# A change to a kernel

A Trainium2 kernel in Tile. Each change is traced through the code before it is run; then its result is given, and at the end why.

## The inputs

From the reference program:

~~~python
D_MODEL = 1024
BATCH = 1
SEQ = 512
DEPTH = 2
N_MIXERS = 2
N_A = (DEPTH + 1) // 2
N_B = DEPTH // 2
MLA_HEADS = 16
MLA_Q_RANK = 512
MLA_KV_RANK = 256
MLA_NOPE = 64
MLA_ROPE = 32
MLA_V = 64
MLA_IN = MLA_Q_RANK + MLA_KV_RANK + MLA_ROPE
DSA_HEADS = 16
DSA_KV_HEADS = 4
DSA_GROUP = DSA_HEADS // DSA_KV_HEADS
DSA_HEAD_DIM = 64
IDX_HEADS = 8
IDX_DIM = 64
TOPK_MAX = 256
DSA_IN = (DSA_HEADS * DSA_HEAD_DIM + 2 * DSA_KV_HEADS * DSA_HEAD_DIM
          + IDX_HEADS * IDX_DIM + IDX_DIM + IDX_HEADS)
MEM_LEN = 256
XA_HEADS = 4
XA_HEAD_DIM = D_MODEL // XA_HEADS
FFN_HIDDEN = -(-8 * D_MODEL // (3 * 256)) * 256
REL_BUCKETS = 32
REL_MAX_DIST = 128
Q_BLOCK = 128
ROPE_BASE = 10000.0
LN_EPS = 1e-5
RMS_EPS = 1e-6
ALPHA = (2 * DEPTH) ** 0.25
BETA = (8 * DEPTH) ** -0.25
kernel_name = "hybrid_mla_dsa_deepnorm_block"
gather_rows = jax.vmap(lambda table, idx: table[idx])
_drawn_inputs = setup_inputs
def setup_inputs(seed: int = 0) -> dict:
    key = jax.random.key(seed)
    ks = jax.random.split(key, 24)
    f32 = jnp.float32
    def w(k, shape, fan_in, scale=1.0):
        return jax.random.normal(k, shape, f32) * (fan_in ** -0.5) * scale
    x = jax.random.normal(ks[0], (BATCH, SEQ, D_MODEL), f32)
    mem = jax.random.normal(ks[1], (BATCH, MEM_LEN, D_MODEL), f32)
    offset = jax.random.randint(ks[2], (BATCH, 1), 0, 1024, dtype=jnp.int32)
    positions = (offset + jnp.arange(SEQ, dtype=jnp.int32)[None, :]).astype(jnp.int32)
    rel_bias = jax.random.normal(ks[3], (REL_BUCKETS, DSA_HEADS), f32) * 0.5
    return {
        "x": x,
        "mem": mem,
        "positions": positions,
        "rel_bias": rel_bias,
        "mla_w_in": w(ks[4], (N_A, D_MODEL, MLA_IN), D_MODEL),
        "mla_q_norm": 1.0 + 0.01 * jax.random.normal(ks[5], (N_A, MLA_Q_RANK), f32),
        "mla_w_uq": w(ks[6], (N_A, MLA_Q_RANK, MLA_HEADS * (MLA_NOPE + MLA_ROPE)), MLA_Q_RANK),
        "mla_kv_norm": 1.0 + 0.01 * jax.random.normal(ks[7], (N_A, MLA_KV_RANK), f32),
        "mla_w_ukv": w(ks[8], (N_A, MLA_KV_RANK, MLA_HEADS * (MLA_NOPE + MLA_V)), MLA_KV_RANK),
        "mla_w_o": w(ks[9], (N_A, MLA_HEADS * MLA_V, D_MODEL), MLA_HEADS * MLA_V, BETA),
        "dsa_w_in": w(ks[10], (N_B, D_MODEL, DSA_IN), D_MODEL),
        "dsa_w_o": w(ks[11], (N_B, DSA_HEADS * DSA_HEAD_DIM, D_MODEL), DSA_HEADS * DSA_HEAD_DIM, BETA),
        "xa_w_q": w(ks[12], (DEPTH, D_MODEL, D_MODEL), D_MODEL),
        "xa_w_kv": w(ks[13], (DEPTH, D_MODEL, 2 * D_MODEL), D_MODEL),
        "xa_w_o": w(ks[14], (DEPTH, D_MODEL, D_MODEL), D_MODEL, BETA),
        "ffn_w_in": w(ks[15], (DEPTH, D_MODEL, 2 * FFN_HIDDEN), D_MODEL),
        "ffn_w_down": w(ks[16], (DEPTH, FFN_HIDDEN, D_MODEL), FFN_HIDDEN, BETA),
        "ln_g": 1.0 + 0.01 * jax.random.normal(ks[17], (DEPTH, 3, D_MODEL), f32),
        "ln_b": 0.01 * jax.random.normal(ks[18], (DEPTH, 3, D_MODEL), f32),
    }
def setup_inputs(seed=0):
    import zlib
    import numpy as np
    out = dict(_drawn_inputs(seed))
    spreads = {}
    factors = {'mla_q_norm': 8.0, 'mla_kv_norm': 8.0}
    for name, (base, spread) in spreads.items():
        noise = np.random.default_rng([zlib.crc32(name.encode()), seed]).standard_normal(out[name].shape)
        drawn = base * np.exp(spread * noise) if base else spread * noise
        out[name] = __import__('jax').numpy.asarray(drawn.astype(out[name].dtype))
    for name, factor in factors.items():
        out[name] = (out[name] * factor).astype(out[name].dtype)
    return out
~~~

## The kernel

This version passes the check below. Parts that the changes do not touch are left out, as marked.

~~~python
import math
from contextlib import ExitStack
import numpy as np
import concourse.bass as bass
import concourse.tile as tile
from concourse import mybir
from concourse.masks import make_identity
from concourse._compat import with_exitstack
F32 = mybir.dt.float32
FR = mybir.dt.float32r
I32 = mybir.dt.int32
AF = mybir.ActivationFunctionType
ALU = mybir.AluOpType
AX = mybir.AxisListType
PSUM = bass.MemoryType.PSUM
DRAM = bass.MemoryType.DRAM
P = 128
S = 512
D = 1024
NT = S // P
NK = D // P
MEM = 256
FFN = 2816
NJ = FFN // P
FFN_GROUPS = ((0, 4), (4, 8), (8, 12), (12, 16), (16, 22))
NG = len(FFN_GROUPS) - 1
FS = FFN_GROUPS[NG][0] * P
ALPHA = 4.0 ** 0.25
LN_EPS = 1e-5
RMS_EPS = 1e-6
BIG = 2.0 ** 100
TOPK = 128
GW = 640
WARM = 8
INV_FREQ = [1.0, 0.5623413324356079, 0.3162277638912201, 0.17782793939113617,
            0.10000000149011612, 0.05623413249850273, 0.03162277489900589, 0.017782794311642647,
            0.009999999776482582, 0.005623413249850273, 0.003162277629598975, 0.0017782794311642647,
            0.0010000000474974513, 0.000562341301701963, 0.0003162277571391314, 0.00017782794020604342]
BUCKET_LO = [0, 1, 2, 3, 4, 5, 6, 7, 8, 9, 10, 11, 12, 13, 14, 15, 16, 19, 21, 24, 27, 31, 35, 40,
             46, 52, 59, 67, 77, 87, 99, 113]
def _constants():
    c = np.zeros((P, 8), np.float32)
    r = np.arange(P)
    c[:, 0] = np.array(INV_FREQ, np.float32)[r % 16]
    sw = (r >= 64) & (r % 32 < 16)
    c[sw, 0] *= -1.0
    c[:64, 1] = 0.25
    c[:64, 2] = np.pi / 2
    lo = np.array(BUCKET_LO, np.float32)
    hi = np.concatenate([lo[1:], [np.float32(3e38)]])
    lo[0] = -3e38
    c[:, 3] = lo[r % 32]
    c[:, 4] = hi[r % 32]
    d = 511.0 - np.arange(GW)
    oh = ((d[None] >= lo[:, None]) & (d[None] < hi[:, None])).astype(np.float32)
    return c, oh
@with_exitstack
def tile_hybrid_mla_dsa_deepnorm_block(ctx: ExitStack, tc: tile.TileContext, A: dict, out: bass.AP):
    nc = tc.nc
    cp = ctx.enter_context(tc.tile_pool(name="cp", bufs=1))
    wp = ctx.enter_context(tc.tile_pool(name="wp", bufs=5))
    tp = ctx.enter_context(tc.tile_pool(name="tp", bufs=2))
    pp = ctx.enter_context(tc.tile_pool(name="pp", bufs=4, space=PSUM))
    dp = ctx.enter_context(tc.tile_pool(name="dp", bufs=1, space=DRAM))
    uid = [0]
    def nm(s):
        uid[0] += 1
        return f"{s}_{uid[0]}"
    def t2(dt=F32, shape=(P, 512)):
        return tp.tile(list(shape), dt, tag="t2", name=nm("t2"), bufs=39)
    def t8(dt=FR, shape=(P, 4, 512)):
        return tp.tile(list(shape), dt, tag="t8", name=nm("t8"), bufs=9)
    def small(n=1):
        return tp.tile([P, n], F32, tag="sm", name=nm("sm"), bufs=32)
    def bank(tag, shape=(P, 512)):
        return pp.tile(list(shape), F32, tag=tag, name=nm("ps"))
    def split(h, l, src, eng=None):
        nc.scalar.copy(h, src)
        (eng or nc.vector).tensor_tensor(l, src, h.bitcast(F32), op=ALU.subtract)
    def split_pe(h, l, ps):
        nc.scalar.copy(h, ps)
        nc.tensor.matmul(ps, identn, h, start=False, stop=True, skip_group_check=True)
        nc.scalar.copy(l, ps)
    def chunk(src, shape, eng=None):
        n = int(np.prod(shape[1:]))
        raw = wp.tile([P, 1024], F32, tag="raw", name=nm("raw"), bufs=3)
        nc.sync.dma_start(raw[:, :n], src)
        h = wp.tile([P, 1024], FR, tag="wh", name=nm("wh"))
        l = wp.tile([P, 1024], FR, tag="wl", name=nm("wl"))
        split(h[:, :n], l[:, :n], raw[:, :n], eng)
        if len(shape) == 2:
            return h[:, :n], l[:, :n]
        k = shape[1]
        return (h[:, :n].rearrange("p (k m) -> p k m", k=k), l[:, :n].rearrange("p (k m) -> p k m", k=k))
    def mm3(ps, st, mv, start, stop, more=False):
        nc.tensor.matmul(ps, st[0], mv[0], start=start, stop=False, skip_group_check=more)
        nc.tensor.matmul(ps, st[0], mv[1], start=False, stop=False, skip_group_check=more)
        nc.tensor.matmul(ps, st[1], mv[0], start=False, stop=stop, skip_group_check=more)
    ident = cp.tile([P, P], F32, name="ident")
    make_identity(nc, ident)
    warm = pp.tile([P, 512], F32, tag="b", name="warm")
    for _ in range(WARM):
        nc.tensor.matmul(warm[:, 0:P], ident, ident, start=True, stop=True)
    identr = cp.tile([P, P], FR, name="identr")
    nc.vector.tensor_copy(identr, ident)
    identn = cp.tile([P, P], FR, name="identn")
    nc.vector.tensor_scalar(identn, ident, -1.0, None, op0=ALU.mult)
    mask = t2()
    nc.gpsimd.memset(mask, 0.0)
    nc.gpsimd.affine_select(out=mask[:, 384:512], in_=mask[:, 384:512], pattern=[[-1, 128]],
                            compare_op=ALU.is_ge, fill=-BIG, base=0, channel_multiplier=1)
    cst = cp.tile([P, 8], F32, name="cst")
    mhalf = cp.tile([P, 1], F32, name="mhalf")
    nc.gpsimd.memset(mhalf, -0.5)
    X = [None, None]
    def x_of(tt):
        return X[tt // 2][:, tt % 2]
    def load_x(src):
        for i in range(2):
            X[i] = t8(F32, (P, 2, D))
            nc.sync.dma_start(X[i], src[2 * P * i:2 * P * i + 2 * P, :].rearrange("(t p) d -> p t d", p=P))
    xsp = dp.tile([S, D], F32, name="xsp")
    scr = dp.tile([5, 16, P, GW], F32, name="scr")
    vscr = dp.tile([16, GW], F32, name="vscr")
    flag = cp.tile([1, 1], I32, name="flag")
    ones = cp.tile([P, 1], F32, name="ones")
    nc.gpsimd.memset(ones, 1.0)
    def hi_lo(src, rows, cols):
        res = []
        for op, arg in ((ALU.arith_shift_right, 16), (ALU.bitwise_and, 0xFFFF)):
            i_ = t2(I32)
            f_ = t2()
            nc.vector.tensor_scalar(i_[:rows, :cols], src, arg, None, op0=op)
            nc.vector.tensor_copy(f_[:rows, :cols], i_[:rows, :cols])
            res.append(f_)
        return res
    raw_x = [t8(F32) for _ in range(2)]
    raw_w = [wp.tile([P, 4, 256], F32, tag="raw", name=nm("raw"), bufs=3) for _ in range(2)]
    xr = A["xT"].rearrange("c p (k t) -> c p k t", k=2)
    wr = A["w_ckv"].rearrange("c p (k m) -> c p k m", k=4)
    for i in range(2):
        nc.sync.dma_start(raw_x[0][:, i], xr[0, :, i])
        nc.scalar.dma_start(raw_w[0][:, 2 * i:2 * i + 2], wr[0, :, 2 * i:2 * i + 2])
    nc.sync.dma_start(raw_x[0][:, 2:4], xr[1])
    nc.scalar.dma_start(raw_w[1], wr[1])
    nc.sync.dma_start(raw_x[1][:, 0:2], xr[2])
    nc.sync.dma_start(raw_x[1][:, 2:4], xr[3])
    NR, NC = 73, 7
    def general_bias():
        yield
        pn = t2(I32)
        for i in range(2):
            nc.sync.dma_start(pn[:NR, NC * i:NC * i + NC], A["positions"][0, i:i + NR * NC].rearrange("(p c) -> p c", c=NC))
        fh, fl = hi_lo(pn[:NR, :2 * NC], NR, 2 * NC)
        dd = t2()
        for f_, o in ((fh, 0), (fl, NC)):
            nc.vector.tensor_tensor(dd[:NR, o:o + NC], f_[:NR, NC:2 * NC], f_[:NR, 0:NC], op=ALU.subtract)
        nc.vector.scalar_tensor_tensor(dd[:NR, 0:NC], dd[:NR, 0:NC], 65536.0, dd[:NR, NC:2 * NC], op0=ALU.mult, op1=ALU.add)
        nc.vector.tensor_scalar(dd[:NR, 0:NC], dd[:NR, 0:NC], 1.0, None, op0=ALU.not_equal)
        fm = small()
        nc.vector.tensor_reduce(fm[:NR], dd[:NR, 0:NC], axis=AX.X, op=ALU.max)
        yield
        pf = bank("a")
        nc.tensor.matmul(pf[0:1, 0:1], fm[:NR], ones[:NR], start=True, stop=True)
        fc = small()
        nc.vector.tensor_scalar(fc[0:1], pf[0:1, 0:1], 0.5, None, op0=ALU.is_gt)
        nc.vector.tensor_copy(flag, fc[0:1])
        yield
        g = nc.gpsimd
        r = nc.values_load(flag[0:1, 0:1], engines=(mybir.EngineType.Pool,), min_val=0, max_val=1)
        with tc.If(r != 0):
            pk_, pq_ = t2(I32), tp.tile([P, NT], I32, tag="sm", name=nm("sm"), bufs=32)
            g.dma_start(pk_, A["positions"].broadcast_to((P, S)))
            for qt in range(NT):
                g.dma_start(pq_[:, qt:qt + 1], A["positions"][0, P * qt:P * qt + P].rearrange("(p c) -> p c", c=1))
# ... lines 176 to 178 left out
            for src, n, h_, l_ in ((pk_, S, kh, kl), (pq_, NT, qh, ql)):
                g.tensor_copy(h_[:, :n], src.bitcast(mybir.dt.int16).rearrange("p (k two) -> p k two", two=2)[:, :n, 1])
                g.tensor_copy(l_[:, :n], src.bitcast(mybir.dt.uint16).rearrange("p (k two) -> p k two", two=2)[:, :n, 0])
            g.tensor_scalar(rel, rel, 8.0, None, op0=ALU.mult)
            de = t2(F32, (P, 4, P))
# ... lines 184 to 187 left out
            for qt in range(NT):
                c0 = 127 + 384 - 128 * qt
                for kb in range(qt + 1):
# ... lines 191 to 196 left out
                    for b in range(32):
                        now, nxt = ge[b % 2], ge[(b + 1) % 2]
                        if b < 31:
                            g.tensor_scalar(nxt, d, float(BUCKET_LO[b + 1]), None, op0=ALU.is_ge)
                            g.tensor_tensor(now, now, nxt, op=ALU.subtract)
                        for c in range(4):
                            dst = acc[c] if b == 0 else tmp
                            g.tensor_tensor(dst, now.unsqueeze(1).broadcast_to((P, 4, P)),
                                            relv[:, b, 4 * c:4 * c + 4].unsqueeze(2).broadcast_to((P, 4, P)), op=ALU.mult)
                            if b:
                                g.tensor_tensor(acc[c], acc[c], tmp, op=ALU.add)
                    for c in range(4):
                        g.dma_start(scr[1 + qt, 4 * c:4 * c + 4, :, c0 + P * kb:c0 + P * kb + P].rearrange("h p k -> p h k"),
                                    acc[c])
        yield
    def bias_table():
        relb = t2()
        nc.sync.dma_start(relb[0:32, 0:16], A["rel_bias"])
        cols = ((0, 512), (512, GW))
        ohs = [t2() for _ in cols]
        for oh, (lo, hi) in zip(ohs, cols):
            nc.sync.dma_start(oh[0:32, 0:hi - lo], A["onehot"][:, lo:hi])
        yield
        for oh, (lo, hi) in zip(ohs, cols):
            pb = bank("a")
            nc.tensor.matmul(pb[0:16, 0:hi - lo], relb[0:32, 0:16], oh[0:32, 0:hi - lo], start=True, stop=True)
            vb = t2()
            nc.scalar.mul(vb[0:16, 0:hi - lo], pb[0:16, 0:hi - lo], 8.0)
            nc.sync.dma_start(vscr[:, lo:hi], vb[0:16, 0:hi - lo])
        yield
    def bias_rows(h):
        dst = scr[0, h]
        nc.sync.dma_start(bass.AP(tensor=dst.tensor, offset=dst.offset, ap=[[GW + 1, P], [1, GW - 1]]),
                          vscr[h:h + 1, 0:GW - 1].broadcast_to((P, GW - 1)))
    def rstd_of(var, scale, eps):
        a = small()
        nc.gpsimd.tensor_scalar(a, var, scale, eps, op0=ALU.mult, op1=ALU.add)
        b = small()
        nc.gpsimd.tensor_tensor(b, a, mhalf, op=ALU.pow)
        return b
    def k_of(tiles, k):
        h, l = tiles[k // 4]
        return h[:, k % 4], l[:, k % 4]
    def load_ln(i, j):
        gb = t8(F32, (P, 2, D))
        nc.sync.dma_start(gb[:, 0], A["ln_g"][i, j:j + 1].broadcast_to((P, D)))
        nc.sync.dma_start(gb[:, 1], A["ln_b"][i, j:j + 1].broadcast_to((P, D)))
        return gb
    LASTS = (((0, 512), (512, 1024)), ((0, 704), (704, 1024)))
    TAIL = ((0, 256), (256, 512))
    class Norm:
        def __init__(self, gb, last=False, spill=False):
            self.gb, self.last, self.spill = gb, last, spill
            self.stats = {}
            self.XT = None if last else [(t8(), t8()) for _ in range(2)]
        def stat(self, tt, n, c0=0, c1=512):
            if tt not in self.stats:
                self.stats[tt] = small(24)
                self.ns = {**getattr(self, "ns", {}), tt: 0}
            i = self.ns[tt]
            self.ns[tt] += 1
            nc.vector.bn_stats(self.stats[tt][:, 6 * i:6 * i + 6], x_of(tt)[:, 512 * n + c0:512 * n + c1])
        def finish(self, tt):
# ... lines 260 to 262 left out
            if self.last:
                for (c0, c1), eng in zip(LASTS[tt == NT - 1], (nc.vector, nc.gpsimd)):
                    sl = slice(c0, c1)
                    nc.vector.scalar_tensor_tensor(x_of(tt)[:, sl], x_of(tt)[:, sl], mv[:, 0:1], self.gb[:, 0, sl],
                                                   op0=ALU.subtract, op1=ALU.mult)
                for (c0, c1), eng in zip(LASTS[tt == NT - 1], (nc.vector, nc.gpsimd)):
                    sl = slice(c0, c1)
                    if eng is nc.vector:
                        eng.scalar_tensor_tensor(x_of(tt)[:, sl], x_of(tt)[:, sl], rs, self.gb[:, 1, sl],
                                                 op0=ALU.mult, op1=ALU.add)
                    else:
                        nc.scalar.mul(x_of(tt)[:, sl], x_of(tt)[:, sl], rs)
                        eng.tensor_tensor(x_of(tt)[:, sl], x_of(tt)[:, sl], self.gb[:, 1, sl], op=ALU.add)
# ... lines 276 to 290 left out
    def residual(ps, tt, n, first, c0=0, c1=512):
        x = x_of(tt)[:, 512 * n + c0:512 * n + c1]
        ps = ps[:, c0:c1]
        if first:
            nc.vector.scalar_tensor_tensor(x, x, ALPHA, ps, op0=ALU.mult, op1=ALU.add)
        else:
            nc.vector.tensor_tensor(x, x, ps, op=ALU.add)
    def out_proj(src, w, kc, norm, first):
        nk = 2 * kc
        for n in range(2):
            ws = [chunk(w(n, c), (P, 2, 512)) for c in range(kc)] if n else None
            if n == 0:
                ps = [bank("b") for _ in range(NT)]
# ... lines 304 to 311 left out
                for tt in range(NT):
                    residual(ps[tt], tt, n, first)
                    if norm:
                        norm.stat(tt, n)
            else:
                for tt in range(NT):
                    ts_ = slice(P * tt, P * tt + P)
                    parts = TAIL if norm.last and tt == NT - 1 else ((0, 512),)
                    for c0, c1 in parts:
                        p1 = bank("b")
# ... lines 322 to 330 left out
    HALVES = ((0, 256), (256, 512))
    def proj(ps, w, XT, cols):
        for k in range(NK):
            xh, xl = k_of(XT, k)
            mm3(ps[:, cols[0]:cols[1]], (w[0][:, k], w[1][:, k]),
                (xh[:, cols[0]:cols[1]], xl[:, cols[0]:cols[1]]), k == 0, k == NK - 1)
    def proj_tiles(ws, XT, halves):
        pss = [bank("a") for _ in ws]
        if halves:
            for cols in HALVES:
                for ps, w in zip(pss, ws):
                    proj(ps, w, XT, cols)
        else:
            for ps, w in zip(pss, ws):
                proj(ps, w, XT, (0, 512))
        return pss
    class Softmax:
        def __init__(self, parts):
            self.parts = parts
            self.nb, self.sm = small(4), small(4)
        def exp(self, i, src, scale, in1=None):
            Sx, nb = self.parts[i], self.nb[:, i:i + 1]
            if in1 is not None:
                nc.vector.tensor_tensor_reduce(out=Sx, in0=src, in1=in1, op0=ALU.add, op1=ALU.min,
                                               scale=-scale, scalar=3e38, accum_out=nb)
                src, scale = Sx, -1.0
            else:
                nc.vector.tensor_reduce(nb, src, axis=AX.X, op=ALU.max)
                nc.vector.tensor_scalar(nb, nb, -scale, None, op0=ALU.mult)
            nc.scalar.activation(Sx, src, AF.Exp, bias=nb, scale=scale, accum_out=self.sm[:, i:i + 1])
        def bcast(self, dst):
            rc = small(4)
            nc.vector.reciprocal(rc, self.sm)
            nc.gpsimd.tensor_copy(dst, rc.unsqueeze(2).broadcast_to((P, 4, 64)))
            return self.parts
        def normalise(self):
            rc = small(4)
            nc.vector.reciprocal(rc, self.sm)
            for i, Sx in enumerate(self.parts):
                nc.vector.tensor_scalar(Sx, Sx, rc[:, i:i + 1], None, op0=ALU.mult)
            return self.parts
    def ts_of(tt):
        return slice(P * tt, P * tt + P)
    XT = [(t8(), t8()) for _ in range(2)]
# ... lines 375 to 377 left out
    def trig():
# ... lines 379 to 384 left out
        for _ in range(2):
            e = math.frexp(rest)[1]
            q = math.ldexp(math.floor(math.ldexp(rest, 11 - e)), e - 11)
            pieces.append(q)
            rest -= q
        pieces.append(rest)
        MAGIC = 1.5 * 2.0 ** 23
        for sh in (20, 10, 0):
            s = 2.0 ** sh
            if sh:
                nc.vector.tensor_scalar(kk, ang, 1.0 / (two_pi * s), MAGIC, op0=ALU.mult, op1=ALU.add)
            else:
                nc.vector.tensor_scalar(kk, ang, 1.0 / two_pi, cst[:, 1:2], op0=ALU.mult, op1=ALU.add)
                nc.vector.tensor_scalar(kk, kk, MAGIC, None, op0=ALU.add)
            nc.vector.tensor_scalar(kk, kk, MAGIC, None, op0=ALU.subtract)
            for q in pieces:
                nc.vector.scalar_tensor_tensor(ang, kk, -q * s, ang, op0=ALU.mult, op1=ALU.add)
            yield
        nc.vector.tensor_scalar(ang, ang, cst[:, 2:3], math.pi, op0=ALU.add, op1=ALU.min)
        nc.vector.tensor_scalar(ang, ang, -math.pi, None, op0=ALU.max)
# ... lines 405 to 408 left out
        nc.scalar.copy(T1[32:64], TK[64:96])
        yield
    TK, T0, T1 = t2(), t2(), t2()
    nc.gpsimd.memset(T0[0:64], 1.0)
    nc.gpsimd.memset(T1[64:128], 1.0)
    ps2 = [bank("b") for _ in range(NT)]
    for c in range(4):
        h, l = XT[c // 2]
        rx, rw = raw_x[c // 2], raw_w[c // 2]
        if c % 2 == 0:
            wh = wp.tile([P, 4, 256], FR, tag="wh", name=nm("wh"))
            wl = wp.tile([P, 4, 256], FR, tag="wl", name=nm("wl"))
        step = 1 if c == 0 else 2
        for i in range(0, 2, step):
            k0 = 2 * (c % 2) + i
# ... lines 424 to 442 left out
    nc.sync.dma_start(cst, A["consts"])
    steps = trig()
    def rms_t(ps, n, tt, g, dst):
        jk = t2()
        ss = small()
        nc.scalar.activation(jk[:, :n], ps[:, :n], AF.Square, accum_out=ss)
        rs = rstd_of(ss, 1.0 / n, RMS_EPS)
        cn = t2()
        nc.vector.scalar_tensor_tensor(cn[:, :n], ps[:, :n], rs, g, op0=ALU.mult, op1=ALU.mult)
        pt = bank("b", (P, 4, P))
        for k in range(n // P):
            nc.tensor.transpose(pt[:, k], cn[:, P * k:P * k + P], ident)
        ts_ = slice(P * tt, P * tt + P)
        split(dst[0][:, :, ts_], dst[1][:, :, ts_], pt[:, 0:n // P])
    MSC = 96.0 ** -0.5
    wts = {}
    V = {}
    OF = {}
# ... lines 461 to 475 left out
    for tt in range(NT):
        ps = bank("a")
        psq.append(ps)
        for k in range(NK):
            xh, xl = k_of(XT, k)
# ... lines 481 to 483 left out
        if tt:
            rms_t(psq[tt - 1], 512, tt - 1, gq, cq)
        next(steps)
    for hv in range(5):
        mla_v(hv)
# ... lines 489 to 495 left out
    for i, k8 in enumerate(K8):
        if i == 0:
# ... lines 498 to 500 left out
            nc.vector.tensor_tensor(k8[64:128, 1], ka[0:64], k8[0:64, 2].bitcast(F32), op=ALU.subtract)
        else:
            nc.gpsimd.tensor_copy(k8[0:64, 2:4], K8[0][0:64, 2:4].bitcast(F32))
            nc.gpsimd.tensor_copy(k8[64:128, 0:2], K8[0][64:128, 0:2].bitcast(F32))
    OTs = []
    def mla_proj(h):
        pr, e = h // 2, h % 2
        if e == 0:
            wts["q"] = chunk(A["w_uq"][pr], (P, 4, 256), nc.gpsimd if pr > 1 else None)
            if pr % 4 == 0:
                wts["k"] = chunk(A["w_uk"][pr // 4], (P, 2, 512))
# ... lines 512 to 528 left out
    def mla_scores(h, q):
# ... lines 530 to 533 left out
        for qt in range(NT):
            n = P * (qt + 1)
            N = max(n, 256)
# ... lines 537 to 541 left out
    def mla_t(h, sx):
# ... lines 543 to 545 left out
        of, rb = OF[pr]
        Ss = sx.bcast(rb[:, :, e])
        PT = []
        for kb in range(NT):
# ... lines 550 to 558 left out
            split(Ph[:, c0:], Pl[:, c0:], pt[:, c0:])
            PT.append((Ph, Pl))
        return PT
    def mla_pv(h, PT):
        pr, e = h // 2, h % 2
        of, rb = OF[pr]
# ... lines 565 to 572 left out
        nc.scalar.copy(tmp[0:64], po[64:128])
        nc.vector.tensor_tensor(of[64 * e:64 * e + 64], po[0:64], tmp[0:64], op=ALU.add)
        if e == 1:
            pr_ = bank("a")
            for qt in range(NT):
                nc.tensor.transpose(pr_[:, P * qt:P * qt + P], rb[:, qt].rearrange("p a b -> p (a b)"), ident)
            nc.vector.tensor_tensor(of, of, pr_, op=ALU.mult)
            if pr < 4:
                oh_, ol_ = OT8[0][:, pr], OT8[1][:, pr]
            else:
                oh_, ol_ = t2(FR), t2(FR)
            OTs.append((oh_, ol_))
            split(oh_, ol_, of)
    table = bias_table()
    next(table)
    OT8 = (t8(), t8())
    qs = {0: mla_proj(0), 1: mla_proj(1)}
    Ss = {0: mla_scores(0, qs[0])}
    qs[2] = mla_proj(2)
    for h in range(16):
        PT = mla_t(h, Ss.pop(h))
        if h + 1 < 16:
            Ss[h + 1] = mla_scores(h + 1, qs[h + 1])
        if h + 3 < 16:
            qs[h + 3] = mla_proj(h + 3)
        mla_pv(h, PT)
        if h + 5 < 16:
            mla_v(h + 5)
        if h == 0:
            next(table)
        else:
            bias_rows(h - 1)
    bias_rows(15)
    load_x(A["x"])
    def load_mem():
        m = []
        for c in range(2):
            raw = wp.tile([P, 4, 256], F32, tag="raw", name=nm("raw"), bufs=3)
            nc.sync.dma_start(raw, A["memT"][c])
            for i in range(2):
                h, l = t2(FR, (P, 2, 256)), t2(FR, (P, 2, 256))
                split(h, l, raw[:, 2 * i:2 * i + 2])
                m += [(h[:, 0], l[:, 0]), (h[:, 1], l[:, 1])]
        return m
    def xa_kv(i, hd, m):
        pk = bank("a", (P, 2, 256))
        for dt in range(2):
            wh, wl = chunk(A["xa_k"][i, 2 * hd + dt], (P, NK, P))
            for k in range(NK):
                mm3(pk[:, dt], (wh[:, k], wl[:, k]), m[k], k == 0, k == NK - 1)
        Kt = (t2(FR, (P, 2, 256)), t2(FR, (P, 2, 256)))
        split(Kt[0], Kt[1], pk)
        ws = [chunk(A["xa_v"][i, hd, c], (P, 4, 256)) for c in range(2)]
        pv = bank("a", (P, 2, 256))
        for mt in range(2):
            for k in range(NK):
                ms = slice(P * mt, P * mt + P)
                w = ws[k // 4]
                mm3(pv[:, mt], (m[k][0][:, ms], m[k][1][:, ms]), (w[0][:, k % 4], w[1][:, k % 4]), k == 0, k == NK - 1)
        Vt = (t2(FR, (P, 2, 256)), t2(FR, (P, 2, 256)))
        split(Vt[0], Vt[1], pv)
        return Kt, Vt
    def cross(i, XT, m, kv0):
        OT = []
        kvs = {0: kv0}
        def q_proj(hd):
            ws = [chunk(A["xa_q"][i, 2 * hd + dt], (P, NK, P)) for dt in range(2)]
            pq = proj_tiles(ws, XT, hd == 0)
            Q = []
            for dt in range(2):
                q = (t2(FR), t2(FR))
                split(q[0], q[1], pq[dt])
                Q.append(q)
            return Q
        def scores(hd, Q):
            Kt = kvs[hd][0]
            Sp = [t2(), t2()]
            sx = Softmax([Sp[qt // 2][:, 256 * (qt % 2):256 * (qt % 2) + 256] for qt in range(NT)])
            for qt in range(NT):
                ps = bank("b")
                ts_ = slice(P * qt, P * qt + P)
                for dt in range(2):
                    mm3(ps[:, 0:256], (Q[dt][0][:, ts_], Q[dt][1][:, ts_]), (Kt[0][:, dt], Kt[1][:, dt]), dt == 0, dt == 1)
                sx.exp(qt, ps[:, 0:256], 1.0 / 16.0)
            return sx
        def pv(hd, sx):
            Ss = sx.normalise()
            Vt = kvs[hd][1]
            PT = []
            for mb in range(2):
# ... lines 663 to 666 left out
                split(p_[0], p_[1], pt)
                PT.append(p_)
            for dt in range(2):
                po = bank("a")
                ds_ = slice(P * dt, P * dt + P)
                for mb in range(2):
                    mm3(po, (Vt[0][:, mb, ds_], Vt[1][:, mb, ds_]), PT[mb], mb == 0, mb == 1)
                o = (t2(FR), t2(FR))
                split(o[0], o[1], po)
                OT.append(o)
        Q = q_proj(0)
        for hd in range(4):
            Ss = scores(hd, Q)
            if hd < 3:
                Q = q_proj(hd + 1)
# ... lines 682 to 684 left out
    def sp_operands(e, o):
        lo, hi = slice(0, 256), slice(256, 512)
# ... lines 687 to 697 left out
        split(s34h, s34l, s34)
        return {"A11": (a11[:, lo], a11[:, hi]), "A12": (oh[:, lo], ol[:, lo]), "A22": (oh[:, hi], ol[:, hi]),
                "S1": (s12h[:, lo], s12l[:, lo]), "S2": (s12h[:, hi], s12l[:, hi]),
                "S3": (s34h[:, lo], s34l[:, lo]), "S4": (s34h[:, hi], s34l[:, hi])}
    def sp_weights(src):
        r1, r2, r3 = t8(F32), t8(F32), t8(F32)
        nc.sync.dma_start(r1, src[:, 0:4])
        nc.sync.dma_start(r2, src[:, 4:8])
        def half(r, i):
            return r[:, 2 * i:2 * i + 2].rearrange("p a b -> p (a b)")
        B11, B12, B22, B21, T2, T3 = half(r1, 0), half(r1, 1), half(r2, 0), half(r2, 1), half(r3, 0), half(r3, 1)
        g = nc.gpsimd
        g.tensor_tensor(T3, B22, B12, op=ALU.subtract)
        g.tensor_tensor(B12, B12, B11, op=ALU.subtract)
        g.tensor_tensor(T2, B22, B12, op=ALU.subtract)
        return {"B11": B11, "T1": B12, "B22": B22, "B21": B21, "T2": T2, "T3": T3}
    def sp_steps(pairs, W, touched):
        c1, c2 = [bank("b"), bank("b")], [bank("b"), bank("b")]
        def radd(ps, tt, n):
            x = x_of(tt)[:, 512 * n:512 * n + 512]
            if (tt, n) in touched:
                nc.vector.tensor_tensor(x, x, ps, op=ALU.add)
            else:
                nc.vector.scalar_tensor_tensor(x, x, ALPHA, ps, op0=ALU.mult, op1=ALU.add)
                touched.add((tt, n))
        prods = (("A11", "B11", c1, True, (0, 0)), ("A12", "B21", c2, True, (0, 0)),
                 ("S2", "T2", c1, False, (0, 1)), ("S1", "T1", c2, True, (2, 1)),
                 ("S4", "B22", c2, False, (0, 1)), ("S3", "T3", c1, False, (2, 1)),
                 ("A22", "T4", c1, False, (2, 0)))
        for op, wn, ps, start, (t0, n) in prods:
            h = wp.tile([P, 1024], FR, tag="wh", name=nm("wh"))
            l = wp.tile([P, 1024], FR, tag="wl", name=nm("wl"))
            split(h, l, W[wn])
            if wn == "B21":
                nc.gpsimd.tensor_tensor(W["B21"], W["B21"], W["T2"], op=ALU.subtract)
                W["T4"] = W["B21"]
            yield
            for t in range(2):
                ts_ = slice(P * t, P * t + P)
                for i, pr in enumerate(pairs):
                    cs = slice(512 * i, 512 * i + 512)
                    mm3(ps[t], (pr[op][0][:, ts_], pr[op][1][:, ts_]), (h[:, cs], l[:, cs]),
                        start and i == 0, i == len(pairs) - 1, not start)
                radd(ps[t], t0 + t, n)
            yield
    def up_operands(XT):
        (b1h, b1l), (b2h, b2l) = XT
        lo, hi = slice(0, 256), slice(256, 512)
        ops = {"B11": [(b1h[:, k, lo], b1l[:, k, lo]) for k in range(4)],
               "B21": [(b2h[:, k, lo], b2l[:, k, lo]) for k in range(4)],
               "B22": [(b2h[:, k, hi], b2l[:, k, hi]) for k in range(4)],
               "T1": [], "T2": [], "T3": [], "T4": []}
        g = nc.gpsimd
        for kp in range(2):
            c1, c2 = slice(256 * kp, 256 * kp + 256), slice(512 + 256 * kp, 768 + 256 * kp)
            q = {n: t2(F32, (P, 2, 256)) for n in ("T1", "T2", "T3", "T4")}
            g.tensor_tensor(q["T1"], X[1][:, :, c1], X[0][:, :, c1], op=ALU.subtract)
            g.tensor_tensor(q["T3"], X[1][:, :, c2], X[1][:, :, c1], op=ALU.subtract)
            g.tensor_tensor(q["T2"], X[1][:, :, c2], q["T1"], op=ALU.subtract)
            g.tensor_tensor(q["T4"], X[0][:, :, c2], q["T2"], op=ALU.subtract)
            for n in ("T3", "T2", "T4", "T1"):
                pt = bank("b", (P, 2, 2, P))
                for k in range(2):
                    for tt in range(2):
                        nc.tensor.transpose(pt[:, k, tt], q[n][:, tt, P * k:P * k + P], ident)
                pt = pt.rearrange("p k t n -> p k (t n)")
                if n == "T1":
                    h, l = b1h[:, 2 * kp:2 * kp + 2, hi], b1l[:, 2 * kp:2 * kp + 2, hi]
                else:
                    h, l = t2(FR, (P, 2, 256)), t2(FR, (P, 2, 256))
                split(h, l, pt)
                ops[n] += [(h[:, k], l[:, k]) for k in range(2)]
        return ops
    def up_weights(src):
        r1, r2 = (wp.tile([P, 1024], F32, tag="raw", name=nm("raw"), bufs=3) for _ in range(2))
        lo, hi = slice(0, 512), slice(512, 1024)
        nc.sync.dma_start(r2, src[1])
        nc.sync.dma_start(r1, src[0])
        g = nc.gpsimd
        def both(r):
            h = wp.tile([P, 1024], FR, tag="wh", name=nm("wh"))
            l = wp.tile([P, 1024], FR, tag="wl", name=nm("wl"))
            split(h, l, r)
            return [(h[:, c].rearrange("p (k m) -> p k m", k=4), l[:, c].rearrange("p (k m) -> p k m", k=4)) for c in (lo, hi)]
        A22 = (t2(FR), t2(FR))
        split(A22[0], A22[1], r2[:, hi])
        g.tensor_tensor(r2[:, hi], r1[:, lo], r2[:, hi], op=ALU.add)
        A11, S1 = both(r2)
        g.tensor_tensor(r1[:, lo], r2[:, lo], r1[:, lo], op=ALU.subtract)
        g.tensor_tensor(r2[:, lo], r2[:, hi], r2[:, lo], op=ALU.subtract)
        g.tensor_tensor(r2[:, hi], r1[:, hi], r2[:, lo], op=ALU.subtract)
        S2, S4 = both(r2)
        S3, A12 = both(r1)
        return {"A11": A11, "S1": S1, "S2": S2, "S4": S4, "S3": S3, "A12": A12,
                "A22": tuple(a.rearrange("p (k m) -> p k m", k=4) for a in A22)}
    def up_block(src, ops, steps):
        W = up_weights(src)
        pa, pc = bank("a"), bank("a")
        lo, hi = slice(0, 256), slice(256, 512)
        a, b, c = pa[:, lo], pc[:, hi], pc[:, lo]
        def prod(ps, w, x, start):
            for k in range(4):
                mm3(ps, (W[w][0][:, k], W[w][1][:, k]), ops[x][k], start and k == 0, k == 3, True)
        sg, t = t2(), t2()
        prod(a, "A11", "B11", True)
        nc.scalar.copy(sg[:, lo], a)
        prod(c, "S1", "T1", True)
        nc.scalar.copy(t[:, hi], c)
        next(steps, None)
        prod(a, "S2", "T2", False)
        nc.scalar.copy(t[:, lo], a)
        prod(c, "S4", "B22", False)
        nc.vector.tensor_tensor(sg[:, hi], c, t[:, lo], op=ALU.add)
        next(steps, None)
        prod(a, "S3", "T3", False)
        nc.vector.tensor_tensor(t[:, hi], a, t[:, hi], op=ALU.add)
        prod(b, "A12", "B21", True)
        nc.vector.tensor_tensor(sg[:, lo], b, sg[:, lo], op=ALU.add)
        next(steps, None)
        nc.scalar.activation(sg, sg, AF.Silu)
        prod(a, "A22", "T4", False)
        nc.vector.tensor_tensor(sg[:, hi], t[:, hi], sg[:, hi], op=ALU.mult)
        nc.vector.tensor_tensor(sg[:, lo], a, sg[:, lo], op=ALU.mult)
        next(steps, None)
        return sg
    def ffn(i, XT, norm_of, between=None):
        touched = set()
        steps = iter(())
        def gate(pg, pu):
            sg = t2()
            nc.scalar.activation(sg, pg, AF.Silu)
            nc.vector.tensor_tensor(sg, pu, sg, op=ALU.mult)
            return sg
        H = []
        for gi, (j0, j1) in enumerate(FFN_GROUPS):
            last = gi == len(FFN_GROUPS) - 1
            if between:
                next(between, None)
            pairs = []
            if not last:
                W = sp_weights(A["ffn_dg"][i, gi])
            for j in range(j0, j1, 2):
                if j == 0:
                    pss = proj_tiles([chunk(A["ffn_in"][i, jj, gu], (P, NK, P)) for jj in (j, j + 1) for gu in range(2)],
                                     XT, True)
                    ops = up_operands(XT)
                    eo = [gate(pss[2 * jj], pss[2 * jj + 1]) for jj in range(2)]
                else:
                    eo = [up_block(A["ffn_in"][i, jj], ops, steps) for jj in (j, j + 1)]
                if last:
                    for sg in eo:
                        hh = (t2(FR), t2(FR))
                        split(hh[0], hh[1], sg)
                        H.append(hh)
                else:
                    pairs.append(sp_operands(*eo))
            if not last:
                steps = sp_steps(pairs, W, touched)
        norm = norm_of()
        out_proj(lambda k: H[k], lambda n, c: A["ffn_dl"][i, n, c], len(H) // 2, norm, False)
        return norm
    mem = load_mem()
    norm = Norm(load_ln(0, 0))
    out_proj(lambda k: OTs[k], lambda n, c: A["mla_o"][n, c], 4, norm, True)
    kv0 = xa_kv(0, 0, mem)
    OT = cross(0, norm.XT, mem, kv0)
    norm = Norm(load_ln(0, 1))
    out_proj(lambda k: OT[k], lambda n, c: A["xa_o"][0, n, c], 4, norm, True)
    norm = ffn(0, norm.XT, lambda: Norm(load_ln(0, 2), spill=True), general_bias())
    r = nc.values_load(flag[0:1, 0:1], engines=(mybir.EngineType.SP,), min_val=0, max_val=1)
    XT = norm.XT
    def stack_q(ps, QA, QB):
        nc.scalar.copy(QA[0:64], ps[0:64])
        nc.scalar.copy(QB[64:128], ps[64:128])
        nc.vector.tensor_tensor(QA[64:128], ps[0:64], QA[0:64].bitcast(F32), op=ALU.subtract)
        nc.vector.tensor_tensor(QB[0:64], ps[64:128], QB[64:128].bitcast(F32), op=ALU.subtract)
    def stack_q_pool(ps, QA, QB):
        f = t2()
        nc.scalar.copy(f, ps)
        nc.scalar.copy(QA[0:64], ps[0:64])
        nc.scalar.copy(QB[64:128], ps[64:128])
        nc.gpsimd.tensor_tensor(QA[64:128], f[0:64], QA[0:64].bitcast(F32), op=ALU.subtract)
        nc.gpsimd.tensor_tensor(QB[0:64], f[64:128], QB[64:128].bitcast(F32), op=ALU.subtract)
    wvs = [chunk(A["w_vi"][:, 264 * k0:264 * k1], (P, k1 - k0, 264)) for k0, k1 in ((0, 3), (3, 6), (6, 8))]
    VD = t8(FR, (P, 4, 4, P))
    wi = cp.tile([P, NT, 8], F32, name="wi")
# ... lines 884 to 894 left out
    KIA, KIB = t2(FR), t2(FR)
    split(KIA, KIB, pk)
    masks = [None] + [t2() for _ in range(1, NT)]
    for j in range(4):
# ... lines 899 to 901 left out
        for qt in range(1, NT):
# ... lines 903 to 905 left out
            for e in range(2):
# ... lines 907 to 912 left out
                if h == 0:
                    nc.vector.tensor_scalar(acc[:, :n], rl[:, :n], wi[:, qt, 0:1], None, op0=ALU.mult)
                else:
                    nc.vector.scalar_tensor_tensor(acc[:, :n], rl[:, :n], wi[:, qt, h:h + 1], acc[:, :n],
                                                   op0=ALU.mult, op1=ALU.add)
# ... lines 918 to 924 left out
    MK = t8()
    nc.vector.tensor_copy(MK[:, 0, 0:256], mk0f[:, 0:256])
    masks[0] = MK[:, 0]
    def topk(qt, its):
        n = P * (qt + 1)
        acc = masks[qt]
        for it in its:
            m8 = tp.tile([P, 8], F32, tag="m8", name=nm("m8"), bufs=4)
            nc.vector.max(out=m8, in_=acc[:, :n])
            nc.vector.match_replace(out=acc[:, :n], in_to_replace=m8, in_values=acc[:, :n], imm_value=-3e38)
        if its[-1] < TOPK // 8 - 1:
            return
        mk = MK[:, qt]
        nc.vector.tensor_scalar(mk[:, :n], acc[:, :n], -2e38, -BIG, op0=ALU.is_gt, op1=ALU.mult)
        masks[qt] = mk
    todo = [(qt, [i]) for qt in range(1, NT) for i in range(TOPK // 8)]
    NTK, NTI = 5, 1
    KA, KB = [], []
    for j in range(2):
        for _ in range(2):
# ... lines 945 to 947 left out
        for e in range(2):
# ... lines 949 to 954 left out
            nc.scalar.copy(kb[64 - 64 * e:128 - 64 * e], kb[64 * e:64 * e + 64].bitcast(F32))
            KA.append(ka)
            KB.append(kb)
    Q = []
    for j in range(8):
        for _ in range(min(NTK, len(todo))):
            topk(*todo.pop(0))
        (pq,) = proj_tiles([chunk(A["w_q"][j], (P, NK, P), nc.gpsimd)], XT, False)
        if j < 4:
            if j % 2 == 0:
                qt8 = t8()
            qa, qb = qt8[:, 2 * (j % 2)], qt8[:, 2 * (j % 2) + 1]
        else:
            qa, qb = t2(FR), t2(FR)
        stack_q_pool(pq, qa, qb)
        Q += [qa, qb]
    OTd = [(t2(FR), t2(FR)) for _ in range(NK)]
    def dsa_scores(qt, g):
        n = P * (qt + 1)
        N = max(n, 256)
# ... lines 975 to 987 left out
    def dsa_t(qt, g, sx):
        rb = t2(F32, (P, 4, 64))
        Ss = sx.bcast(rb)
        PT = []
        for kb in range(qt + 1):
            pt = bank("a")
            for i in range(4):
                if qt < 2:
                    nc.tensor.matmul(pt[:, P * i:P * i + P], Ss[i][:, P * kb:P * kb + P], ident, start=(i == 0), stop=(i == 3))
                else:
                    nc.tensor.transpose(pt[:, P * i:P * i + P], Ss[i][:, P * kb:P * kb + P], ident)
            Ph, Pl = t2(FR), t2(FR)
            (split_pe if qt < 2 else split)(Ph, Pl, pt)
            PT.append((Ph, Pl))
        return rb, PT
    def dsa_pv(qt, g, rb, PT):
# ... lines 1004 to 1010 left out
        OF = t2(F32, (P, 2, P))
# ... lines 1012 to 1019 left out
        for i in range(2):
            oh_, ol_ = OTd[2 * g + i]
            split(oh_[:, ts_], ol_[:, ts_], OF[:, i], nc.gpsimd if qt < 3 else None)
    items = [(qt, g) for qt in range(NT) for g in range(4)]
    LA = 12
    Ss, PT = {}, {}
    def run_s(i):
        if i < 16:
            Ss[i] = dsa_scores(*items[i])
    def run_t(i):
        PT[i] = dsa_t(*items[i], Ss.pop(i))
# ... lines 1031 to 1033 left out
    for i in range(16):
        a = 1 if i < LA else 0
        if i != LA:
            run_s(i + 1 + a)
            run_t(i + a)
        dsa_pv(*items[i], *PT.pop(i))
        for _ in range(NTI):
# ... lines 1041 to 1047 left out
    OT = cross(1, norm.XT, mem, kv0)
# ... lines 1049 to 1051 left out
def _fm(w):
    k, m = w.shape
    return w.reshape(k // P, P, m // P, P).transpose(2, 1, 0, 3).reshape(m // P, P, k)
def _tm(w, kk, n):
    k, m = w.shape
    return w.reshape(k // (P * kk), kk, P, m // n, n).transpose(3, 0, 2, 1, 4).reshape(m // n, k // (P * kk), P, kk * n)
def _quarters(w):
    w = w.reshape(NG, 2, 2, P, 2, 512)
    q = [w[:, :, a, :, b].transpose(0, 2, 1, 3) for a, b in ((0, 0), (0, 1), (1, 1), (1, 0))]
    return np.concatenate(q, 2)
def layout(inputs):
    I = {k: np.asarray(v) for k, v in inputs.items()}
# ... lines 1064 to 1078 left out
    for h in range(16):
        nope, rope = uq[:, h, :64], uq[:, h, 64:]
        rs = [rope, rope[:, 16:], rope[:, :16]]
        cols += [nope] + rs if h % 2 == 0 else rs + [nope]
    uq = np.concatenate(cols, 1)
    f["w_uq"] = uq.reshape(4, P, 8, 256).transpose(2, 1, 0, 3).reshape(8, P, 1024)
# ... lines 1085 to 1100 left out
    f["xa_o"] = np.stack([_tm(I["xa_w_o"][i], 2, 512) for i in range(2)])
    f["ffn_in"] = np.stack([np.stack([_fm(I["ffn_w_in"][i][:, :FFN]), _fm(I["ffn_w_in"][i][:, FFN:])], 1) for i in range(2)])
    f["ffn_in"][:, 2:, :, :, :512] = f["ffn_in"][:, 2:, ::-1, :, :512].copy()
    f["ffn_dg"] = np.stack([_quarters(I["ffn_w_down"][i][:FS]) for i in range(2)])
    f["ffn_dl"] = np.stack([_tm(I["ffn_w_down"][i][FS:], 2, 512) for i in range(2)])
# ... lines 1106 to 1109 left out
def kernel(**inputs):
# ... lines 1111 to 1115 left out
    A = {k: nc.dram_tensor(f"in_{k}_dram", v.shape, mybir.dt.from_np(v.dtype), kind="ExternalInput").ap()
         for k, v in f.items()}
    out = nc.dram_tensor("out_0_dram", (S, D), F32, kind="ExternalOutput").ap()
# ... lines 1119 to 1123 left out
~~~

## The check

Each version is built for the chip and then run in the instruction-level simulator with its race detector on. The run must end, and the outputs must be finite and agree with the reference within bounds. A version can fail by a data race, a semaphore race, a deadlock, NaN or inf, wrong values, a read of memory that it has not written, or a refusal by the build. The simulator fills memory that was never written with NaN and refuses most reads of bytes that still belong to an earlier tile. Tile gives a tile its slot at its first write; tiles of one tag take their slots in the order in which the code first writes them, while other ready work may be reordered; a deadlock over slots is found when the kernel is built.

## Change 1, to the kernel above

~~~diff
--- before.py
+++ after.py
@@ -67,7 +67,7 @@
         uid[0] += 1
         return f"{s}_{uid[0]}"
     def t2(dt=F32, shape=(P, 512)):
-        return tp.tile(list(shape), dt, tag="t2", name=nm("t2"), bufs=39)
+        return tp.tile(list(shape), dt, tag="t2", name=nm("t2"), bufs=35)
     def t8(dt=FR, shape=(P, 4, 512)):
         return tp.tile(list(shape), dt, tag="t8", name=nm("t8"), bufs=9)
     def small(n=1):
@@ -83,7 +83,7 @@
         nc.scalar.copy(l, ps)
     def chunk(src, shape, eng=None):
         n = int(np.prod(shape[1:]))
-        raw = wp.tile([P, 1024], F32, tag="raw", name=nm("raw"), bufs=3)
+        raw = wp.tile([P, 1024], F32, tag="raw", name=nm("raw"), bufs=5)
         nc.sync.dma_start(raw[:, :n], src)
         h = wp.tile([P, 1024], FR, tag="wh", name=nm("wh"))
         l = wp.tile([P, 1024], FR, tag="wl", name=nm("wl"))
@@ -135,7 +135,7 @@
             res.append(f_)
         return res
     raw_x = [t8(F32) for _ in range(2)]
-    raw_w = [wp.tile([P, 4, 256], F32, tag="raw", name=nm("raw"), bufs=3) for _ in range(2)]
+    raw_w = [wp.tile([P, 4, 256], F32, tag="raw", name=nm("raw"), bufs=5) for _ in range(2)]
     xr = A["xT"].rearrange("c p (k t) -> c p k t", k=2)
     wr = A["w_ckv"].rearrange("c p (k m) -> c p k m", k=4)
     for i in range(2):
@@ -607,7 +607,7 @@
     def load_mem():
         m = []
         for c in range(2):
-            raw = wp.tile([P, 4, 256], F32, tag="raw", name=nm("raw"), bufs=3)
+            raw = wp.tile([P, 4, 256], F32, tag="raw", name=nm("raw"), bufs=5)
             nc.sync.dma_start(raw, A["memT"][c])
             for i in range(2):
                 h, l = t2(FR, (P, 2, 256)), t2(FR, (P, 2, 256))
@@ -769,7 +769,7 @@
                 ops[n] += [(h[:, k], l[:, k]) for k in range(2)]
         return ops
     def up_weights(src):
-        r1, r2 = (wp.tile([P, 1024], F32, tag="raw", name=nm("raw"), bufs=3) for _ in range(2))
+        r1, r2 = (wp.tile([P, 1024], F32, tag="raw", name=nm("raw"), bufs=5) for _ in range(2))
         lo, hi = slice(0, 512), slice(512, 1024)
         nc.sync.dma_start(r2, src[1])
         nc.sync.dma_start(r1, src[0])
~~~

### Trace

1. Hunks, in order:
- `t2`: tag "t2" in `tp` goes from 39 to 35 slots of 512 fp32 (2 KiB per partition).
- `chunk`: tag "raw" in `wp` goes from 3 to 5 slots of 1024 fp32 (4 KiB).
- `raw_w`, `load_mem`, `up_weights`: the same tag, the same new count.
No shape, index, operand, bank or semaphore is written differently.

2. Is there still space? Tag "t2" gives back 4 × 2048 = 8192 bytes per partition. Tag "raw" takes 2 × 4096 = 8192 bytes. The net change is 0 bytes, so the SBUF total stays as it was. All five printed "raw" sites say `bufs=5`, so the tag is consistent.

3. Can more raw slots break an order? `raw_w` holds 2, `load_mem` 2, `up_weights` 2, and each `chunk` 1. Tiles six apart now share a slot at distance 5 instead of 3. Tile derives the wait before each reuse from the recorded readers. A larger count only loosens it; no race comes from here.

4. The other direction: does any stretch need more than 35 t2 tiles live before a release is possible? Cross attention at hd = 2 holds mem 8 (2 chunks × 2 × (h, l)), OT 8 from heads 0 and 1, next Q 4, Vt 2, and possibly the next Kt/Vt 4 (the call is left out). That is 26. Sp 2 and PT 4 give 32. The first `o` pair is written after the transposes have released Sp, again 32. The second pair's `split` follows the last matmul that reads PT. The stretch fits 35.

5. FFN, `up_operands`: T2, T3 and T4 each keep two h/l pairs, one per `kp`: 3 × 2 × 2 = 12 tiles for the whole ffn (T1 goes into b1h/b1l). `sp_operands` returns views of a11, oh, ol, s12h, s12l, s34h, s34l, apparently 7 tiles per pair, though their allocation is partly left out. Two pairs per group make 14.

6. Middle trip, group 2, block 1: 12 + 14 + A22 2 + sg, t 2 = 30. Four `next(steps, None)` calls finish two products and free both a11 tiles. At the end of block 2, four products are done: 8 old tiles remain, plus 12 ops, 2 eo, 7 new and about 2 temporaries, 31. It fits. Sixteen calls exhaust the generator before the group ends. Group 4 puts H (12) in place of new pairs and stays at a similar level.

7. Group 3, first act: `next(between, None)` is the fourth call, so it traces the `tc.If(r != 0)` body. The preceding pairs are untouched, because their `steps` only advance inside the coming `up_block` calls. Live: 12 + 14 = 26. The body needs `pk_`, `kh`, `kl`, `rel`, `de`, four `acc` and `tmp`. `pk_` and `de` are printed as t2; the other allocations are left out, but kh and kl span 512 columns and acc and tmp are [P,4,P], each a t2-sized tile. With d and ge inside `de` that is 10: 36 in all. It fitted 39 and exceeds 35 by one.

8. Can something release a slot first? Within the body `pk_` is dead after the int16/uint16 copies; if its slot returns inside the If, the need is exactly 35. If d or ge are separate tiles, it does not suffice. Outside, the pairs are freed only by `sp_steps`, whose `wh`/`wl` tiles are first written after those of the next `up_weights`. There `split(A22[0], A22[1], r2[:, hi])` must read r2 before the add overwrites it, and A22 is a later t2 tile than the If's. So the pairs cannot be freed ahead of the If: a closed cycle when the body needs more than 9 at once.

9. DSA: OTd 16 and late Q 8 make 24. At i = 11, PT of items 11 and 12 is 6 + 8 and rb 2, reaching 40 even against 39. That already relied on PV matmuls of item 11 releasing PT early, which write only PSUM. KA/KB and the score tiles are left out; this place has less slack than before but cannot be settled. MLA tile counts are left out too.

10. Weighing: values, space and races are unaffected. The only risk is slot exhaustion, sharpest at the If body beside 26 held tiles, where the printed lines suggest 36 against 35 with one possible early release. The forecast is a slot deadlock at build, with considerable uncertainty from the omitted allocations.

Verdict before the run: it deadlocks (chance of passing: 42 in 100).

### Result

The version deadlocked.

~~~text
DeadlockException: Deadlock detected!
Tile raw_1353_10062 (needed by I-10065, InstDMACopy from kernel.py::775) is waiting for a slot of tag 'raw' of pool 'wp' (bufs=5); all of that tag's slots are held by raw_1304_9722, raw_1305_9723, raw_1326_9884, raw_1327_9885, raw_1354_10063.
Tile t8_1301_9714 (needed by I-9717, InstDMACopy from kernel.py::704) is waiting for a slot of tag 't8' of pool 'tp' (bufs=9); all of that tag's slots are held by t8_1193_5784, t8_1194_5785, t8_1195_5786, t8_656_2520, t8_657_2522, t8_934_4126, t8_935_4127, t8_936_4128, t8_937_4129.
Tile t2_1288_6460 (needed by I-6459, BassTileConditionalBlock from kernel.py::171) is waiting for a slot of tag 't2' of pool 'tp' (bufs=35); only 26 of that tag's slots are held (by t2_1018_4735, t2_1019_4736, t2_1021_4744, t2_1022_4745, t2_1024_4753, t2_1025_4754, t2_1032_4777, t2_1033_4778, t2_1035_4786, t2_1036_4787, t2_1038_4795, t2_1039_4796, t2_1238_6113, t2_1239_6114, t2_1240_6115, t2_1241_6124, t2_1242_6125, t2_1243_6126, t2_1244_6127, t2_1281_6430, t2_1282_6431, t2_1283_6432, t2_1284_6441, t2_1285_6442, t2_1286_6443, t2_1287_6444), but this control-flow block can't start until as many [cut]
If the tiles on a line above must be live at the same time, raise bufs= for their tag or give some of them another tag.
  line 1119, in kernel: with tile.TileContext(nc) as tc:
~~~

## Trying a fix

Steps 7 and 8 found this: t2_1288 is `pk_`, and its If block cannot start beside 26 held slots because `bufs=35` leaves nine. The message is cut before its demand. The repair moves the block's tiles to `wp`; `raw_1353` and `t8_1301` wait downstream.

~~~diff
--- before.py
+++ after.py
@@ -148,4 +148,8 @@
     NR, NC = 73, 7
     def general_bias():
+        made = []
+        def t2(dt=F32, shape=(P, 512)):
+            made.append(0)
+            return wp.tile(list(shape), dt, tag=("raw", "wh", "wl")[len(made) % 3], name=nm("gb"), bufs=5)
         yield
         pn = t2(I32)
~~~

The names from 1288 up to `t8_1301` allow 13 tiles in the block, `pq_` among them, so at most 12 are t2-sized. Over three tags that is four each, within five slots. Earlier users of those tags need nothing from the If, and later ones queue behind it. No space is added. The main risk is the DSA stretch of step 9, which 35 slots may not carry and which this deadlock would have hidden. Chance of passing: 60 in 100.

The patched version passed the check.

The run confirms that 35 "t2" slots carry the rest of the build, the DSA stretch included, once the block's `t2()` calls go to `wp`; which of its tiles beyond `pk_` and `de` use `t2()` is in left-out lines. The patch cures the fault for the check and keeps every count of the change; it was not run on a chip. The block, and `pn` and `dd` before it, borrow `wp` slots. At most 12 t2-sized tiles is a bound from the names in the message, and the run does not count them.

## Why change 1 failed

This conditional block is scheduled as one unit, so it starts only when the slots for its tiles are free together; the message states this for the "t2" tag. By the stated Tile rule, tiles of one tag are first written in code order. The A22 tiles therefore stay behind the block, and so does the work that would free the two pairs. Before the change, 39 slots left 13 beside the same holders, which was enough.

On a chip. The build stops while the instructions are being ordered, so no program exists and nothing reaches a chip.

The trace in hindsight. The forecast was right, and steps 7 and 8 decided it. The seven tiles per pair, a guess in step 5, are confirmed by the holders that the message lists.

False: step 2, "All five printed "raw" sites": there are four (`chunk`, `raw_w`, `load_mem`, `up_weights`). Step 3, "Tiles six apart now share a slot at distance 5": six apart is not distance 5, and nothing shown here fixes how far apart two tiles of one slot are.

Step 7's ten tiles and "36 in all" rested on left-out allocations; the message proves only more than nine. Step 8's early release inside the If could not help, because the block could not start at all. Step 9's DSA doubt also rested on left-out lines; the patched version passes with 35 slots, so that stretch fits.

To carry over. When a change takes slots from a tag that a `tc.If` body uses, count the tiles held when the block is met, add all the slots the block asks for, and check whether the holders' release depends on anything that must come after the block, such as tiles of the same tag that are first written after it.
